# A change to a kernel

A Trainium2 kernel in raw Bass. Each change is traced through the code before it is run; then its result is given, and at the end why.

## The inputs

From the reference program:

~~~python
D_MODEL = 1024
BATCH = 1
SEQ = 512
DEPTH = 2
DEC_BATCH = 1
DEC_SEQ = 32
PAST_LEN = 256
CHUNK = 64
Q_BLOCK = 128
N_MEM = 256
MEM_HEADS = 4
MEM_HEAD = D_MODEL // MEM_HEADS
MEM_SCALE = MEM_HEAD ** -0.5
RG_WIDTH = D_MODEL // 4
RG_BLOCKS = 4
RG_BLOCK = RG_WIDTH // RG_BLOCKS
CONV_W = 4
LRU_C = 8.0
RW_HEADS = 4
RW_HEAD = 64
RW_WIDTH = RW_HEADS * RW_HEAD
RW_DECAY_LORA = 32
RW_A_LORA = 32
RW_G_LORA = 64
RW_IN = 3 * RW_WIDTH + RW_DECAY_LORA + RW_A_LORA + RW_G_LORA
RW_SPLITS = [RW_WIDTH, 2 * RW_WIDTH, 3 * RW_WIDTH, 3 * RW_WIDTH + RW_DECAY_LORA,
             3 * RW_WIDTH + RW_DECAY_LORA + RW_A_LORA]
GN_EPS = 64e-5
L2_EPS = 1e-12
MLA_HEADS = 8
QK_NOPE = 64
QK_ROPE = 32
V_HEAD = 64
Q_LORA = 256
KV_LORA = 128
MLA_IN = Q_LORA + KV_LORA + QK_ROPE
MLA_WIDTH = MLA_HEADS * V_HEAD
MLA_SCALE = (QK_NOPE + QK_ROPE) ** -0.5
ROPE_BASE = 10000.0
MIX_IN = 2 * RG_WIDTH + RW_IN + MLA_IN
MIX_SPLITS = [RG_WIDTH, 2 * RG_WIDTH, 2 * RG_WIDTH + RW_IN]
EPS = 1e-6
~~~

The reference program's inputs, by name, type and shape:

~~~text
x_prompt: float32 [1, 512, 1024]
x_sample: float32 [1, 32, 1024]
state_rg_conv: float32 [2, 1, 3, 256]
state_rg_h: float32 [2, 1, 256]
state_rw_shift: float32 [2, 1, 896]
state_rw_wkv: float32 [2, 1, 4, 64, 64]
cache_mla_ckv: float32 [2, 1, 256, 128]
cache_mla_krope: float32 [2, 1, 256, 32]
cache_mem_k: float32 [2, 1, 256, 4, 256]
cache_mem_v: float32 [2, 1, 256, 4, 256]
mem_prompt: float32 [1, 256, 1024]
norm_mix: float32 [2, 1024]
w_in: float32 [2, 1024, 1824]
rg_conv_w: float32 [2, 4, 256]
rg_conv_b: float32 [2, 256]
rg_wa: float32 [2, 4, 64, 64]
rg_ba: float32 [2, 256]
rg_wx: float32 [2, 4, 64, 64]
rg_bx: float32 [2, 256]
rg_lambda: float32 [2, 256]
rw_mu: float32 [2, 896]
rw_w0: float32 [2, 256]
rw_w2: float32 [2, 32, 256]
rw_a0: float32 [2, 256]
rw_a2: float32 [2, 32, 256]
rw_g2: float32 [2, 64, 256]
rw_k_k: float32 [2, 256]
rw_k_a: float32 [2, 256]
rw_r_k: float32 [2, 4, 64]
rw_gn_w: float32 [2, 256]
rw_gn_b: float32 [2, 256]
mla_q_norm: float32 [2, 256]
mla_kv_norm: float32 [2, 128]
mla_w_uq: float32 [2, 256, 8, 96]
mla_w_uk: float32 [2, 128, 8, 64]
mla_w_uv: float32 [2, 128, 8, 64]
w_out: float32 [2, 1024, 1024]
norm_mem: float32 [2, 1024]
norm_mem_kv: float32 [2, 1024]
mem_w_q: float32 [2, 1024, 4, 256]
mem_w_k: float32 [2, 1024, 4, 256]
mem_w_v: float32 [2, 1024, 4, 256]
mem_w_o: float32 [2, 4, 256, 1024]
norm_ffn: float32 [2, 1024]
ffn_w1: float32 [2, 1024, 4096]
ffn_w2: float32 [2, 4096, 1024]
norm_final: float32 [1024]
~~~

## The kernel

This version passes the check below. Parts that the changes do not touch are left out, as marked.

~~~python
import numpy as np
import concourse.bass as bass
from concourse import mybir
from contextlib import ExitStack
DEPTH, SEQ, DEC, PAST, D = 2, 512, 32, 256, 1024
T = SEQ + DEC
HALF = T // 2
KT = D // 128
MEM, MHEADS = 256, 4
RG_COLS, CONV = 2, 4
RGW = (CONV - 1) + SEQ + (CONV - 1) + DEC
XCW = RGW - (CONV - 1)
# ... lines 13 to 15 left out
CH = 64
# ... lines 17 to 20 left out
HEADS, NOPE, ROPE = 8, 64, 32
# ... lines 22 to 24 left out
KEYS = T + PAST
# ... lines 26 to 50 left out
for _name, _w in (("ident", 128), ("ones", 128), ("bones", 128), ("mask2", 256), ("lev", 7 * CH),
                  ("id64", CH), ("cos", T), ("sin", T), ("reset", FR), ("maskk", SEQ), ("g_final", 8)):
# ... lines 53 to 55 left out
IN = ["x6", "g0", "g1", "x2", "x3", "x0", "x1", "gate0", "gate1", "cq0", "cq1", "ckv", "x4", "x5", "kr"]
# ... lines 57 to 71 left out
def evac_value(layer, tile):
    eng = EVAC_ENGINE[STREAM[tile][0]]
    return eng, layer * EVAC_PER_LAYER[eng] + sum(
        EVAC_ENGINE[t[0]] == eng and t in EVACUATED for t in STREAM[:tile + 1])
OUTS = [("y_out", (128, 8, T)), ("last_out", (DEPTH, 128, 30)), ("wkv_out", (DEPTH, 128, 2, 2, 64)),
# ... lines 77 to 84 stand in the diff
        USES.append(("p", 5 * (_h + 1) + _b))
MUNITS = [(h, b) for h in range(MHEADS) for b in range(5)]
MEM_STEPS = [("", 0)] * 18
for _u, (_h, _b) in enumerate(MUNITS):
    MEM_STEPS += [("score", _u), ("turn", _u - 1) if _u else ("", 0),
                  ("weigh", 4 * (_h - 1) + _b) if _h and _b < 4 else ("", 0)] + [("", 0)] * (_b == 4)
MEM_STEPS += [("turn", len(MUNITS) - 1)] + [("weigh", 4 * MHEADS - 4 + _i) for _i in range(4)]
DIVIDES = {_i + 2: _n for _i, (_kind, _n) in enumerate(MEM_STEPS) if _kind == "score"}
def chunks_of(g):
    return (0, 1) if g < NG - 1 else (0,)
LANES = [list(range(0, NG - 1, 2)), [NG - 1] + list(range(1, NG - 1, 2))]
def lane_of(g):
    return int(g in LANES[1])
def _rec_steps():
    lanes = []
    for groups in LANES:
        lane = []
        for g in groups:
            lane += [("tokens", g, 0), ("score_l", g, 0), ("score_m", g, 0), ("merge", g, 0)]
            for b in range(1, LEVELS):
                lane += [("cross", g, b), ("merge", g, b)]
            lane += [("solve", g, 0), ("blocks", g, 0)] + [("state", g, c) for c in chunks_of(g)]
        lanes.append(lane)
    alone = len(lanes[1]) - len(lanes[0]) - 3
    lanes[1], first = lanes[1][alone:], lanes[1][:alone]
    slots = [("factor", 0, i) for i in range(FACTOR_STEPS)] + first
    for pair in zip(*lanes):
        slots += pair
    return slots + lanes[1][-3:], FACTOR_STEPS + alone
# ... lines 114 to 120 stand in the diff
    for i in range(len(REC_STEPS)):
        order += "r"
        if i < FACTOR_STEPS:
            order += ("", "aaa", "aaa", "a", "a")[i]
# ... lines 125 to 130 left out
    return order + "a" * (ATT_STEPS - order.count("a"))
TURNS = _turns()
PER_LAYER = {
# ... lines 134 to 139 left out
    "decay_cum": 1, "decay_exp": 1, "factors": 1,
    "tok_T": NG, "tok_out": NG, "score_l": NG, "score_l_out": NG, "score_m": NG, "score_m_out": NG,
    "cross": (LEVELS - 1) * NG, "cross_out": (LEVELS - 1) * NG, "merge": LEVELS * NG, "merge_out": LEVELS * NG,
    "mv": NG, "mv_out": NG, "solve": NG, "solve_out": NG, "blocks": NG, "blocks_out": NG,
# ... lines 144 to 151 stand in the diff
}
def build(nc, wall, lw_d, vec_d, cst_d, x_d, mem_d, mks_d, mvs_d, outs):
    F32, F32R = mybir.dt.float32, mybir.dt.float32r
    ALU = mybir.AluOpType
# ... lines 156 to 158 left out
    with ctx:
# ... lines 160 to 166 left out
        def carve(at, limit, **shapes):
            got = []
            for name, shape in shapes.items():
                col[name] = at
                got.append(place(name, at, (128,) + shape, F32)[(slice(None),) * (len(shape) + 1)])
# ... lines 172 to 176 left out
        xT, hT, ring, lw, vec, derv, cst, rs, stat, last_rows, mrs = carve(
            0, ARENA, xT=(8, T), hT=(8, T), ring=(RING, 8, 128), lw=(NLW,), vec=(DEPTH, NV), derv=(DEPTH, 12),
# ... lines 179 to 185 left out
        xs, kk, cq, ckv, kr, rg, gate, raw, ell, bneg, aq, ak, aP, aPT = carve(
# ... lines 187 to 199 left out
        S, = carve(col["end"], MIX, S=(3, 2, CH))
# ... lines 201 to 204 left out
        LG, MG, XX, P, TK, BK = ([a, b] for a, b in zip(ctx0, ctx1))
# ... lines 206 to 216 left out
        PS = ctx.enter_context(nc.psum_tensor("PS", [128, 8 * 512], F32))
        def C(name, a, b, rows=slice(0, 128)):
            return cst[rows, CST[name] + a:CST[name] + b]
        def V(l, name, i=0):
            return vec[:, l, VEC[name] + i:VEC[name] + i + 1]
        def W(name, a, b, rows=slice(0, 128)):
            return lw[rows, LW[name] + a:LW[name] + b]
        def bc(ap, n):
            return ap.unsqueeze(1).to_broadcast([ap.shape[0], n, ap.shape[-1]])
        def plain(ap):
            return ap.bitcast(F32)
        def pair(ap, n=2):
            return ap.rearrange("p (a b) -> p a b", a=n)
        ident, ones, bones = (C(n, 0, 128) for n in ("ident", "ones", "bones"))
        rows_of = [slice(0, 64), slice(64, 128)]
# ... lines 232 to 237 left out
        def bank(i, a=0, b=512):
            return PS[:, i * 512 + a:i * 512 + b]
# ... lines 240 to 253 left out
        before = dict(sq_ready=8, sq_added=7, rms_sum=1, rms_rstd=1)
        def at(l, name, i=1):
            return before.get(name, 0) + l * PER_LAYER[name] + i
        def tile_no(l, st, i=0):
            return l * NT + TILE[(st, i)]
        def wait_tile(e, l, st, i):
            e.wait_ge(pe_done, tile_no(l, st, i) + 1)
        def wait_evac(e, l, st, i):
# ... lines 262 to 290 stand in the diff
            mine = [step for step in REC_STEPS if step[0] == kind]
# ... lines 292 to 297 stand in the diff
            left = list(programs)
            while left:
                left = [p for p in left if next(p, "end") != "end"]
        def values_bank(l, i):
# ... lines 302 to 306 left out
        def _(e):
# ... lines 308 to 320 left out
            for k in range(8):
                e.wait_ge(y_ready, k + 1)
                e.dma_start(outs["y_out"][:, k, :], hT[:, k, :]).then_inc(stored["y"], 16)
            e.wait_ge(stored["y"], 16 * 8)
        @block.gpsimd
        def _(e):
# ... lines 327 to 336 left out
            for l in range(DEPTH):
# ... lines 338 to 345 left out
                e.tensor_copy(pair(last_rows[:, 26:30]), rh[:, :, SEQ - 1:T:DEC]).then_inc(s["rows_kept"], 1)
                for c, a in ((0, SEQ), (3, RGW - 3)):
                    e.tensor_copy(pair(last_rows[:, 14:26])[:, :, c:c + 3], rg[:, :, a:a + 3])
                wait_evac(e, l, "in", IN.index("x5"))
# ... lines 350 to 359 left out
                e.wait_ge(s["state_out"], at(l, "state_out", nth("state", NG - 1)))
# ... lines 361 to 387 left out
        def _(e):
            def mm(out, a, b, start=True, stop=True):
                return e.matmul(out, lhsT=a, rhs=b, start=start, stop=stop)
# ... lines 391 to 401 left out
            def beside_in(l, i):
                if i == 0:
                    rms(3 * l)
                elif i in (2, 3):
# ... lines 406 to 412 left out
                    rows = slice(32 * m, 32 * m + 32)
# ... lines 414 to 444 left out
            def dense_steps(l, st, group=None, h_from=0):
                for i in range(*((0, {"in": N_IN}.get(st, 8)) if group is None else (8 * group, 8 * group + 8))):
# ... lines 447 to 482 left out
                    if (st, i) == ("out", 1) and l == 0:
                        e.wait_ge(msq_added, 7)
                        mm(bank(6, 0, MEM), ones, msq[:, 0, :]).then_inc(mem_sum, 1)
# ... lines 486 to 490 left out
            for l in range(DEPTH):
                dense(l, "in", h_from=0)
                def part(out, a, b, start=True):
                    return e.matmul(out, lhsT=a, rhs=b, start=start, stop=True, skip_group_check=True)
                def tokens(g):
                    x, n = lane_of(g), 64 * len(chunks_of(g))
                    cols = slice(GRP * g, GRP * g + n)
                    e.wait_ge(s["factors"], at(l, "factors"))
                    i = LANES[x].index(g)
                    if i:
                        p = LANES[x][i - 1]
                        e.wait_ge(s["y_out"], at(l, "y_out", nth("state", p, chunks_of(p)[-1])))
                    for t in range(2):
                        e.transpose(bank(2 * x, 128 * t, 128 * t + 128)[0:n, :], xs[:, 4 + t, cols], ident)
                        e.transpose(bank(2 * x, 256 + 128 * t, 384 + 128 * t)[0:n, :], afr[:, 0, t, cols], ident)
                        e.transpose(bank(2 * x + 1, 128 * t, 128 * t + 128)[0:n, :], be[:, t, cols], ident)
                        last = e.transpose(bank(2 * x + 1, 256 + 128 * t, 384 + 128 * t)[0:n, :], ke[:, t, cols],
                                           ident)
                    last.then_inc(s["tok_T"], 1)
                def quads(g):
                    return [(h, c) for h, c in ((0, 0), (1, 1), (0, 1), (1, 0)) if c in chunks_of(g)]
                def score_l(g):
                    x = lane_of(g)
                    e.wait_ge(s["tok_out"], at(l, "tok_out", nth("tokens", g)))
                    for t in range(2):
                        for h, c in quads(g):
                            f = frames(g, c)
                            part(bank(2 * x + h, 128 * t, 128 * t + 128)[rows_of[c], :], bf[rows_of[h], t, f],
                                 afr[rows_of[h], :, t, f])
# ... lines 520 to 526 stand in the diff
                    x = lane_of(g)
                    e.wait_ge(s["score_l_out"], at(l, "score_l_out", nth("score_l", g)))
                    for t in range(2):
                        for h, c in quads(g):
                            f = frames(g, c)
                            last = part(bank(2 * x + h, 128 * t, 128 * t + 128)[rows_of[c], :], kf[rows_of[h], t, f],
                                        afr[rows_of[h], :, t, f])
                    last.then_inc(s["score_m"], 1)
                def cross(g, b):
                    x = lane_of(g)
                    e.wait_ge(s["merge_out"], at(l, "merge_out", nth("merge", g, b - 1)))
# ... lines 538 to 564 stand in the diff
                            for h in range(2):
                                for c in chunks_of(g):
                                    r, v = rows_of[c], 2 * t + h
                                    last = part(bank(2 * x + 1, 256 + 64 * v, 320 + 64 * v)[r, :],
                                                MG[x][r, 2 * h + t, 0:64], TK[x][r, 0, 64 * v:64 * v + 64])
                        last.then_inc(s["mv"], 1)
                def solve(g):
                    x = lane_of(g)
                    e.wait_ge(s["merge_out"], at(l, "merge_out", nth("merge", g, LEVELS - 1)))
                    e.wait_ge(s["mv_out"], at(l, "mv_out", nth("solve", g)))
                    for t in range(2):
                        for h in range(2):
                            for c in chunks_of(g):
                                r, v = rows_of[c], 2 * t + h
                                last = part(bank(2 * x, 128 * v, 128 * v + 128)[r, :], XX[x][r, 1, 2 * h + t, :],
                                            TK[x][r, 1:3, 64 * v:64 * v + 64])
                    last.then_inc(s["solve"], 1)
                def blocks(g):
                    x = lane_of(g)
                    e.wait_ge(s["solve_out"], at(l, "solve_out", nth("solve", g)))
                    WY = TK[x][:, 1:3, :].rearrange("p a (b n) -> p (a b) n", b=2)
                    for t in range(2):
                        for i, (h, c) in enumerate(quads(g)):
                            r, v, w = rows_of[c], 2 * t + h, 2 * h + t
                            o = bank(2 * x + c)[rows_of[h], :]
                            tok = [m[r, 64 * v:64 * v + 64] for m in (TK[x][:, 0, :], BK[x][:, 0, :], BK[x][:, 1, :])]
                            V, B, Ke = tok
                            part(o[:, 128 + 64 * t:192 + 64 * t], Ke, V, t == 0)
                            part(o[:, 64 * t:64 * t + 64], WY[r, v, 0:64], B, False)
                            part(o[:, 256 + 64 * t:320 + 64 * t], WY[r, v, 0:64], LG[x][r, w, 64:128], False)
                            part(o[:, 384 + 64 * t:448 + 64 * t], V, MG[x][r, w, 64:128], False)
                        for h, c in quads(g):
                            r, v, w = rows_of[c], 2 * t + h, 2 * h + t
# ... lines 598 to 602 left out
                def state(g, c):
                    x, n = lane_of(g), 2 * g + c
                    e.wait_ge(s["blocks_out"], at(l, "blocks_out", nth("blocks", g)))
                    if 0 < n < NCH - 1:
                        e.wait_ge(s["state_out"], at(l, "state_out", nth("state", (n - 1) // 2, (n - 1) % 2)))
# ... lines 608 to 616 left out
                def recurrence():
                    for kind, g, b in REC_STEPS:
# ... lines 619 to 624 left out
                        elif kind == "cross":
                            cross(g, b)
# ... lines 627 to 634 left out
                        yield
                    yield from group_norm()
                def group_norm():
# ... lines 638 to 640 left out
                    yield
# ... lines 642 to 644 left out
                    yield
                    e.wait_ge(s["gn_rstd"], at(l, "gn_rstd"))
                    for t in range(2):
                        last = halves(Q(t), W("low", 128 * t, 128 * t + 128, rows_of[1]), xs[64:128, 6, 0:T])
                    last.then_inc(s["g_out"], 1)
                    yield
                def project(n):
# ... lines 652 to 675 stand in the diff
                        nk = 128 * b + 128
                        mm(o[:, 0:nk], aq[0:MKD, h % 2, 128 * b:128 * b + 128],
                           ak[0:MKD, h % 2, 0:nk]).then_inc(s["a_score"], 1)
                    else:
                        mm(o[0:DEC, 0:KEYS - SEQ], aq[0:QKD, h % 2, SEQ:T],
                           ak[0:QKD, h % 2, SEQ:KEYS]).then_inc(s["a_score"], 1)
                def turn(u):
                    h, b = UNITS[u]
                    e.wait_ge(s["a_norm"], at(l, "a_norm", u + 1))
                    if u:
                        e.wait_ge(s["a_T_out"], at(l, "a_T_out", u))
                    if b < 4:
                        for j in range(b + 1):
                            last = e.transpose(bank(6, 128 * j, 128 * j + 128),
                                               aP[:, u % 2, 128 * j:128 * j + 128], ident)
                    else:
                        e.transpose(bank(6, 0, DEC)[0:DEC, :], aP[0:DEC, u % 2, 0:DEC], ident[0:DEC, 0:DEC])
                        for j in range(2):
                            last = e.transpose(bank(6, 128 * j + 128, 128 * j + 128 + DEC),
                                               aP[0:DEC, u % 2, DEC + 128 * j:DEC + 128 * j + 128],
                                               ident[0:DEC, 0:DEC])
                    last.then_inc(s["a_T"], 1)
                def weigh(u):
                    h, b = UNITS[u]
                    e.wait_ge(s["a_T_out"], at(l, "a_T_out", u + 1))
                    if u >= 1:
# ... lines 702 to 713 stand in the diff
                                      aPT[:, u % 2, 128 * j + 128:128 * j + 128 + DEC], False, j == 1)
# ... lines 715 to 721 stand in the diff
                        score(u)
                        if u:
                            turn(u - 1)
                        yield
                        if h + 1 < HEADS:
                            project(5 * (h + 1) + b)
                        if u >= 2:
                            weigh(u - 2)
                        yield
                    turn(len(UNITS) - 1)
                    weigh(len(UNITS) - 2)
                    yield
# ... lines 734 to 740 stand in the diff
                    src = ckv[:, 128 * n:128 * n + (128 if n < 4 else DEC)] if n < 5 else \
                        W("ckv", 128 * (n - 5), 128 * (n - 4))
                    wait_bank(e, l, ("v", n))
                    mm(bank(bank_of(("v", n)))[0:src.shape[-1], :], src, W("uv", 0, 512)).then_inc(s["v_mm"], 1)
# ... lines 745 to 750 left out
                def attention_mem():
                    for kind, n in MEM_STEPS:
                        if kind == "score":
# ... lines 754 to 761 left out
                            m = 128 if b < 4 else DEC
                            keys = mkp if b < 4 else mks
                            for j in range(2):
                                last = mm(bank(4 + u % 2, 0, MEM)[0:m, :], mq[:, 2 * h + j, 128 * b:128 * b + m],
# ... lines 766 to 796 left out
        def _(e):
            steps = 0
            def act(out, in_, f, **kw):
                return e.activation(out, in_, f, **kw)
# ... lines 801 to 805 left out
            def split(n):
# ... lines 807 to 809 left out
                act(wH[:, n % SPLIT], ring[:, n % RING], ACT.Copy).then_inc(w_hi, 1)
# ... lines 811 to 824 left out
            def scaled_hi(l, gain, k):
                act(hH[:, k, :], xT[:, k, :], ACT.Copy, scale=V(l, gain, k)).then_inc(s["h_hi"], 1)
            def mixed_hi(src, k):
                act(hH[:, k, :], src[:, k, :], ACT.Copy).then_inc(s["h_hi"], 1)
# ... lines 829 to 837 left out
            for l in range(DEPTH):
                for i in range(N_IN):
# ... lines 840 to 888 left out
                    elif i == 12:
                        wait_evac(e, l, "in", IN.index("ckv"))
                        act(lat_sq[:, 0:2, :], cq, ACT.Square)
                        act(lat_sq[:, 2, :], ckv, ACT.Square).then_inc(s["lat_sq"], 1)
# ... lines 893 to 897 left out
                def decays():
                    e.wait_ge(s["decay_cum"], at(l, "decay_cum"))
                    act(decay.rearrange("p n t -> p t n"),
                        Lc.rearrange("p t (n i) -> p t n i", i=CH)[:, :, :, CH - 1], ACT.Exp, scale=-1.0)
# ... lines 902 to 905 left out
                def tokens_out(g):
                    x, r = lane_of(g), live(g)
                    e.wait_ge(s["tok_T"], at(l, "tok_T", nth("tokens", g)))
                    act(TK[x][r, 0:2, :], pair(bank(2 * x))[r], ACT.Copy)
                    act(BK[x][r], pair(bank(2 * x + 1))[r], ACT.Copy).then_inc(s["tok_out"], 1)
# ... lines 911 to 920 stand in the diff
                    x, r = lane_of(g), live(g)
                    e.wait_ge(s["solve"], at(l, "solve", nth("solve", g)))
                    act(TK[x][r, 1:3, :], pair(bank(2 * x))[r], ACT.Copy).then_inc(s["solve_out"], 1)
                def recurrence():
                    for kind, g, b in REC_STEPS:
                        if kind == "factor" and b == 2:
# ... lines 927 to 933 left out
                        yield
                    yield from group_norm()
                def group_norm():
                    e.wait_ge(s["gn_mean"], at(l, "gn_mean"))
                    act(ell[:, :, 0:T], yrw[:, :, 0:T], ACT.Square).then_inc(s["gn_sq"], 1)
                    yield
# ... lines 940 to 944 left out
                    yield
                    yield
                    e.wait_ge(stored["wkv"], 32 * (l + 1))
                    split(tile_no(l, "out", 0))
                    split(tile_no(l, "out", 1))
                    yield
                def nope_out(n):
# ... lines 952 to 958 stand in the diff
                def keys_out(n):
# ... lines 960 to 967 stand in the diff
                    h, b = UNITS[u]
                    e.wait_ge(s["a_T"], at(l, "a_T", u + 1))
                    if b < 4:
                        last = act(aPT[:, u % 2, 0:128 * b + 128], bank(6, 0, 128 * b + 128), ACT.Copy)
                    else:
                        act(aPT[0:DEC, u % 2, 0:DEC], bank(6, 0, DEC)[0:DEC, :], ACT.Copy)
                        last = act(pair(aPT[:, u % 2, 128:384])[:, :, 0:DEC],
                                   pair(bank(6, 128, 384))[:, :, 0:DEC], ACT.Copy)
                    last.then_inc(s["a_T_out"], 1)
                def head_out(u):
                    h, b = UNITS[u]
# ... lines 979 to 988 stand in the diff
                        n, nk = (128, 128 * b + 128) if b < 4 else (DEC, KEYS - SEQ)
                        e.wait_ge(s["a_max"], at(l, "a_max", u + 1))
                        act(aP[0:n, u % 2, 0:nk], bank(bank_of(("s", u)), 0, nk)[0:n, :], ACT.Exp, scale=MLA_SCALE,
                            bias=stat[0:n, 18 + u % 2:19 + u % 2],
                            accum_out=stat[0:n, 20 + u % 2:21 + u % 2]).then_inc(s["a_exp"], 1)
                        if u:
# ... lines 995 to 1001 stand in the diff
                    turned_out(len(UNITS) - 1)
                    head_out(len(UNITS) - 2)
# ... lines 1004 to 1010 stand in the diff
                    if j == 5:
                        e.wait_ge(s["rg_done"], at(l, "rg_done"))
                    n = DEC if j == 4 else 128
                    e.wait_ge(s["v_mm"], at(l, "v_mm", j + 1))
                    act(values(j)[0:n, :], bank(bank_of(("v", j)))[0:n, :], ACT.Copy).then_inc(s["v_out"], 1)
# ... lines 1016 to 1018 left out
                e.wait_ge(s["a_o"], at(l, "a_o", 40))
                for k in range(8):
                    mixed_hi(hT if k >= 2 else rgo, k)
                for i in range(8):
# ... lines 1023 to 1033 left out
                    if i == 5:
                        e.wait_ge(s["mem_scaled"], at(l, "mem_scaled"))
                        act(memH[:, :, :], mem32, ACT.Copy).then_inc(s["mem_hi"], 1)
                    wait_evac(e, l, "out", i)
                    square(3 * l + 1, i)
                for st in ("mk", "mv"):
                    for i in range(8):
# ... lines 1041 to 1050 left out
                        if st == "mk":
                            act(mkp[:, i, :], bank(2 * (tile_no(l, st, i) % 2), 0, 256),
                                ACT.Copy).then_inc(evac["act"], 1)
                        else:
                            o = values_bank(l, i) * 512
                            act(mvp[:, :, 128 * i - 128:128 * i + 128], pair(PS[:, o:o + 1024])[:, :, 0:256],
                                ACT.Copy).then_inc(evac["act"], 1)
# ... lines 1058 to 1063 left out
                def attention_mem():
                    for kind, n in MEM_STEPS:
# ... lines 1066 to 1071 left out
                        elif kind == "turn":
# ... lines 1073 to 1075 left out
                            act(mPT[:, h % 2, :, 128 * b:128 * b + m], pair(bank(6, 0, 256))[:, :, 0:m],
                                ACT.Copy).then_inc(s["m_T_out"], 1)
                        elif kind == "weigh":
                            a, b = ((0, SEQ), (SEQ, T))[n % 2]
                            e.wait_ge(s["m_pv"], at(l, "m_pv", n + 1))
                            act(oT[:, n // 2, a:b], bank(7, 0, b - a), ACT.Copy).then_inc(s["m_o"], 1)
# ... lines 1082 to 1115 left out
        def _(e):
# ... lines 1117 to 1171 left out
            for l in range(DEPTH):
# ... lines 1173 to 1178 left out
                for i, name in enumerate(IN):
# ... lines 1180 to 1184 left out
                    if name[0] == "x":
                        tt(raw[:, t, 1:1 + SEQ], ps[:, 0:SEQ], rs[:, 0:SEQ], ALU.mult)
                        tt(raw[:, t, 2 + SEQ:RWW], ps[:, SEQ:T], rs[:, SEQ:T], ALU.mult).then_inc(evac["dve"], 1)
# ... lines 1188 to 1203 left out
                    elif name == "ckv":
                        tt(ckv, ps, rs, ALU.mult).then_inc(evac["dve"], 1)
                    elif name == "kr":
                        tt(kr[rope, :], ps[rope, :], C("cos", 0, T, rope), ALU.mult)
                        tt(aq[rope, 0, :], ps[swap, :], C("sin", 0, T, swap), ALU.mult).then_inc(evac["dve"], 1)
# ... lines 1209 to 1213 left out
                    else:
                        tt(rg[:, t, 3:3 + SEQ], ps[:, 0:SEQ], rs[:, 0:SEQ], ALU.mult)
                        tt(rg[:, t, 6 + SEQ:RGW], ps[:, SEQ:T], rs[:, SEQ:T], ALU.mult).then_inc(evac["dve"], 1)
# ... lines 1217 to 1265 left out
                    elif i == 12:
# ... lines 1267 to 1271 left out
                        stt(ckv, ckv, V(l, "kv_norm"), lat_r[:, 1, :], ALU.mult, ALU.mult).then_inc(s["ckv_n"], 1)
# ... lines 1273 to 1281 left out
                def decay_sums(i):
                    if i == 0:
                        for t in range(2):
                            ins = e.tensor_tensor_scan(Lc[:, t, :], C("reset", 0, FR), ell[:, t, :], 0.0, ALU.mult,
# ... lines 1286 to 1289 left out
                    by_chunk = lambda m: m.rearrange("p t (n i) -> p (t n) i", i=CH)
                    end = by_chunk(Lc)[:, :, CH - 1:CH].to_broadcast([128, 2 * NCH, CH])
# ... lines 1292 to 1300 left out
                    tt(bf, bneg, bf, ALU.mult)
                    tt(afr[:, 1, :, :], xs[:, 0:2, :], afr[:, 1, :, :], ALU.mult).then_inc(s["factors"], 1)
                def score_l_out(g):
                    x, r = lane_of(g), live(g)
# ... lines 1305 to 1321 stand in the diff
                    e.wait_ge(s["solve"], at(l, "solve", nth("solve", g)))
                    n = len(chunks_of(g))
                    d = decay[:, 2 * g:2 * g + n, :].rearrange("p c t -> p (c t)")
                    link(tt(P[x][:, 0:2 * n, :], bc(C("id64", 0, CH), 2 * n),
                            d.unsqueeze(2).to_broadcast([128, 2 * n, CH]), ALU.mult))
                def blocks_out(g):
                    x, n = lane_of(g), len(chunks_of(g))
                    e.wait_ge(s["blocks"], at(l, "blocks", nth("blocks", g)))
                    AD, rp = halves_of(XX[x])
                    tt(XX[x][:, 0, 0:2 * n, :].rearrange("p (c t) n -> p c (t n)", t=2), two_banks(x, 0, 128)[:, 0:n, :],
                       P[x][:, 0:2 * n, :].rearrange("p (c t) n -> p c (t n)", t=2), ALU.add)
                    for c in chunks_of(g):
                        ins = tt(rp[:, c, :, :], pair(bank(2 * x + c, 256, 384)), afr[:, 1, :, frames(g, c)], ALU.add)
                    ins.then_inc(s["blocks_out"], 1)
                def states_out(g, c):
                    x, n = lane_of(g), 2 * g + c
                    e.wait_ge(s["state_mm"], at(l, "state_mm", nth("state", g, c)))
                    m = min(CH, T - CH * n)
                    e.tensor_copy(S[:, 2 if n == NCH - 1 else (n + 1) % 2, :, :], pair(bank(2 * x + c, 128, 256))).then_inc(s["state_out"], 1)
                    e.tensor_copy(yrw[:, :, CH * n:CH * n + m], pair(bank(2 * x + c, 384, 512))[:, :, 0:m])\
                        .then_inc(s["y_out"], 1)
                def recurrence():
                    for kind, g, b in REC_STEPS:
# ... lines 1345 to 1359 left out
                        yield
                    yield from group_norm()
                def group_norm():
# ... lines 1363 to 1366 left out
                    yield
                    yield
# ... lines 1369 to 1375 left out
                    for t in range(2):
                        ins = tt(hT[:, 2 + t, :], Q(t), yrw[:, t, 0:T], ALU.mult)
                    ins.then_inc(s["rw_y"], 1)
                    yield
                    split(tile_no(l, "out", 0))
                    split(tile_no(l, "out", 1))
                    yield
                def queries_out(n):
# ... lines 1384 to 1390 stand in the diff
                    tt(q[rope, :], ps[rope, :], C("cos", a, b, rope), ALU.mult)
                    tt(rs[rope, a:b], ps[swap, :], C("sin", a, b, swap), ALU.mult).then_inc(s["q_read"], 1)
                    e.wait_ge(s["q_read"], at(l, "q_read", i))
                    tt(q[rope, :], q[rope, :], rs[rope, a:b], ALU.add).then_inc(s["q_out"], 1)
# ... lines 1395 to 1405 left out
                def size(b):
                    return (128, 128 * b + 128) if b < 4 else (DEC, KEYS - SEQ)
                def attention():
                    for j in range(2):
                        e.tensor_copy(ak[rope, j, 0:T], kr[rope, :])
# ... lines 1411 to 1423 stand in the diff
                    yield
                weave(recurrence(), attention())
                for k in range(8):
                    mixed_lo(l, 8, hT if k >= 2 else rgo, k)
# ... lines 1428 to 1501 left out
            for k in range(8):
                stt(hT[:, k, :], xT[:, k, :], C("g_final", k, k + 1), rs, ALU.mult, ALU.mult).then_inc(y_ready, 1)
# ... lines 1504 to 1508 left out
def _constants(norm_final):
    f = np.float32
    c = np.zeros((128, NCST), f)
    def put(name, a, rows=slice(0, 128)):
# ... lines 1513 to 1515 left out
    same = row // CH == col // CH
# ... lines 1517 to 1540 left out
def kernel(**inputs):
# ... lines 1542 to 1546 left out
    def rows(m):
# ... lines 1548 to 1555 left out
    def put(name, at, m, r=slice(0, 128)):
# ... lines 1557 to 1615 left out
    last = o["last_out"]
# ... lines 1617 to 1623 left out
    ckv = o["ckv_out"].transpose(0, 2, 1)[:, None]
# ... lines 1625 to 1630 left out
~~~

## The check

Each version is built for the chip and then run in the instruction-level simulator with its race detector on. The run must end, and the outputs must be finite and agree with the reference within bounds. A version can fail by a data race, a semaphore race, a deadlock, NaN or inf, wrong values, a read of memory that it has not written, or a refusal by the build. The simulator fills memory that was never written with NaN and refuses most reads of bytes that still belong to an earlier tile.

## Change 1, to the kernel above

~~~diff
--- before.py
+++ after.py
@@ -77,8 +77,9 @@
         ("ckv_out", (DEPTH, 128, T)), ("kr_out", (DEPTH, ROPE, T)),
         ("memk_out", (DEPTH, 128, 8, MEM)), ("memv_out", (DEPTH, 128, 2, D))]
 UNITS = [(h, b) for h in range(HEADS) for b in range(5)]
-PIECES = [(0, 256), (256, 512), (512, T)]
-USES = [("v", j) for j in range(5)] + [("p", 3), ("p", 4), ("v", 5), ("v", 6), ("p", 0), ("p", 1), ("p", 2)]
+PIECES = [(0, T // 2), (T // 2, T), (0, T // 2), (T // 2, T), (T, KEYS)]
+USES = [("v", j) for j in range(5)] + [("p", p) for p in (2, 3, 4)] + [("v", 5), ("v", 6), ("p", 0), ("p", 1)]
+FIRST = len(USES)
 for _u, (_h, _b) in enumerate(UNITS):
     USES.append(("s", _u))
     if _h + 1 < HEADS:
@@ -114,7 +115,7 @@
 LEVELS = 6
 FACTOR_STEPS = 5
 REC_STEPS, ALONE = _rec_steps()
-ATT_STEPS = 3 + 2 * len(UNITS) + 1
+ATT_STEPS = 2 + 2 * len(UNITS) + 1
 NORM_STEPS = 4
 def _turns():
     order = ""
@@ -144,8 +145,8 @@
     "state_mm": NCH, "state_out": NCH, "y_out": NCH,
     "gn_sum": 4, "gn_mean": 1, "gn_sq": 1, "gn_rstd": 1, "g_out": 1, "rw_y": 1,
     "lat_sq": 1, "lat_sum": 1, "lat_rstd": 1, "cq_n": 1, "ckv_n": 1, "kr_ready": 1,
-    "v_mm": 7, "v_out": 7, "q_mm": 3 * HEADS, "q_read": 3 * HEADS, "nope_out": 3 * HEADS, "q_out": 3 * HEADS, "k_mm": 2 * HEADS,
-    "k_out": 2 * HEADS,
+    "v_mm": 7, "v_out": 7, "q_mm": 2 * HEADS, "q_read": 2 * HEADS, "nope_out": 2 * HEADS, "q_out": 2 * HEADS, "k_mm": 3 * HEADS,
+    "k_out": 3 * HEADS,
     "a_score": 40, "a_max": 40, "a_exp": 40, "a_norm": 40, "a_T": 40, "a_T_out": 40, "a_pv": 40, "a_o": 40,
     "m_score": 20, "m_max": 20, "m_exp": 20, "m_norm": 20, "m_T": 20, "m_T_out": 20, "m_pv": 16, "m_o": 16,
     "mem_scaled": 1, "mem_hi": 1, "memn": 1, "hid_sq": 32, "hid_hi": 32, "hid_lo": 32,
@@ -262,29 +263,34 @@
             eng, v = evac_value(l, TILE[(st, i)])
             e.wait_ge(evac[eng], v)
         def bank_of(use):
-            return 4 + USES.index(use) % 2
+            i = USES.index(use)
+            return 4 + (i % 2 if i < FIRST else use[0] == "p")
         def values(j):
             return av[:, (j + 2) % 7, :]
         def wait_bank(e, l, use):
-            i = USES.index(use)
-            if i < 2:
+            same = [u for u in USES[:USES.index(use)] if bank_of(u) == bank_of(use)]
+            if not same:
                 return
-            kind, n = USES[i - 2]
+            kind, n = same[-1]
             if kind == "v":
                 e.wait_ge(s["v_out"], at(l, "v_out", n + 1))
             elif kind == "s":
                 e.wait_ge(s["a_exp"], at(l, "a_exp", n + 1))
-            elif n % 5 < 3:
-                e.wait_ge(s["q_read"], at(l, "q_read", 3 * (n // 5) + n % 5 + 1))
-                e.wait_ge(s["nope_out"], at(l, "nope_out", 3 * (n // 5) + n % 5 + 1))
+            elif n % 5 < 2:
+                e.wait_ge(s["q_read"], at(l, "q_read", 2 * (n // 5) + n % 5 + 1))
+                e.wait_ge(s["nope_out"], at(l, "nope_out", 2 * (n // 5) + n % 5 + 1))
             else:
-                e.wait_ge(s["k_out"], at(l, "k_out", 2 * (n // 5) + n % 5 - 2))
+                e.wait_ge(s["k_out"], at(l, "k_out", 3 * (n // 5) + n % 5 - 1))
         def weave(recurrence, attention):
             for turn in TURNS:
                 next(recurrence if turn == "r" else attention, None)
             for program in (recurrence, attention):
                 for _ in program:
                     pass
+        def weighed(n):
+            return bank(5, 384, 384 + n)
+        def crossed(x, a=0, b=256):
+            return bank(7, 256 * x + a, 256 * x + b)
         def two_banks(x, a, b, rows=slice(0, 128)):
             return PS[rows, 1024 * x:1024 * x + 1024].rearrange("p (h n) -> p h n", h=2)[:, :, a:b]
         def nth(kind, g, b=0):
@@ -292,6 +298,8 @@
             return mine.index((kind, g, b)) + 1
         def live(g):
             return slice(0, 64 * len(chunks_of(g)))
+        def far(g):
+            return slice(0, 128) if len(chunks_of(g)) == 2 else rows_of[1]
         def frames(g, c):
             return slice(GRP * g + CH * c, GRP * g + CH * c + CH)
         def in_turn(*programs):
@@ -520,7 +528,7 @@
                     for t in range(2):
                         for h, c in quads(g):
                             f = frames(g, c)
-                            last = part(bank(2 * x + h, 256 + 64 * t, 320 + 64 * t)[rows_of[c], :],
+                            last = part(bank(2 * x + h, 256 + 64 * t, 320 + 64 * t)[rows_of[1 - c], :],
                                         afr[rows_of[h], 0, t, f], bf[rows_of[h], t, f])
                     last.then_inc(s["score_l"], 1)
                 def score_m(g):
@@ -538,27 +546,31 @@
                     for w in range(4):
                         for c in chunks_of(g):
                             r = rows_of[c]
-                            last = part(bank(2 * x + 1, 64 * w, 64 * w + 64)[r, :], LG[x][r, w, 0:64],
+                            last = part(crossed(x, 64 * w, 64 * w + 64)[rows_of[1 - c], :], LG[x][r, w, 0:64],
                                         XX[x][r, 0, w, :])
                     last.then_inc(s["cross"], 1)
                 def merge(g, b):
                     x = lane_of(g)
                     if b == 0:
                         e.wait_ge(s["score_m_out"], at(l, "score_m_out", nth("score_m", g)))
+                        for c in range(2):
+                            q = rows_of[1 - c]
+                            unit = ident[q, CH * (1 - c):CH * (1 - c) + CH], bc(C("id64", 0, CH, q), 4)
+                            part(pair(bank(2 * x, 0, 256), 4)[rows_of[c]], *unit)
+                            part(pair(bank(2 * x + 1, 0, 256), 4)[q], *unit)
                         for c in chunks_of(g):
-                            r = rows_of[c]
-                            unit = ident[r, CH * c:CH * c + CH]
-                            part(pair(bank(2 * x), 8)[r], unit, bc(C("id64", 0, CH, r), 8))
-                            part(bank(2 * x, 0, 256)[r, :], unit, P[x][r].rearrange("p a b -> p (a b)"), False)
+                            q = rows_of[1 - c]
+                            part(bank(2 * x, 0, 256)[rows_of[c], :], ident[q, CH * (1 - c):CH * (1 - c) + CH],
+                                 P[x][q].rearrange("p a b -> p (a b)"), False)
                     else:
                         e.wait_ge(s["cross_out"], at(l, "cross_out", nth("cross", g, b)))
                     for w in range(4):
                         for c in chunks_of(g):
-                            r = rows_of[c]
+                            r, q = rows_of[c], rows_of[1 - c]
                             if 0 < b < LEVELS - 1:
-                                part(bank(2 * x, 64 * w, 64 * w + 64)[r, :], XX[x][r, 1, w, :], P[x][r, w, :], False)
-                            last = part(bank(2 * x, 256 + 64 * w, 320 + 64 * w)[r, :], P[x][r, w, :],
-                                        XX[x][r, 1, w, :] if b else C("id64", 0, CH, r), False)
+                                part(bank(2 * x, 64 * w, 64 * w + 64)[r, :], XX[x][q, 1, w, :], P[x][q, w, :], False)
+                            last = part(bank(2 * x + 1, 64 * w, 64 * w + 64)[q, :], P[x][q, w, :],
+                                        XX[x][q, 1, w, :] if b else C("id64", 0, CH, q), False)
                     last.then_inc(s["merge"], 1)
                     if b == LEVELS - 1:
                         for t in range(2):
@@ -652,24 +664,21 @@
                     h, p = n // 5, n % 5
                     wait_bank(e, l, ("p", n))
                     o = bank(bank_of(("p", n)))
-                    if p < 3:
-                        a, b = PIECES[p]
+                    a, b = PIECES[p]
+                    if p < 2:
                         for k in range(2):
                             last = mm(o[:, 0:b - a], W("uq", (k * HEADS + h) * 128, (k * HEADS + h + 1) * 128),
                                       cq[:, k, a:b], k == 0, k == 1)
                         last.then_inc(s["q_mm"], 1)
-                    elif p == 3:
-                        mm(o[0:64, :], W("uk", 64 * h, 64 * h + 64), ckv[:, 0:SEQ]).then_inc(s["k_mm"], 1)
                     else:
-                        mm(o[0:64, 0:DEC], W("uk", 64 * h, 64 * h + 64), ckv[:, SEQ:T])
-                        mm(o[0:64, DEC:DEC + PAST], W("uk", 64 * h, 64 * h + 64),
-                           W("ckv", 0, PAST)).then_inc(s["k_mm"], 1)
+                        mm(o[0:64, 0:b - a], W("uk", 64 * h, 64 * h + 64),
+                           ckv[:, a:b] if p < 4 else W("ckv", 0, PAST)).then_inc(s["k_mm"], 1)
                 def score(u):
                     h, b = UNITS[u]
                     if b == 0:
-                        e.wait_ge(s["q_out"], at(l, "q_out", 3 * h + 3))
-                        e.wait_ge(s["nope_out"], at(l, "nope_out", 3 * h + 3))
-                        e.wait_ge(s["k_out"], at(l, "k_out", 2 * h + 2))
+                        e.wait_ge(s["q_out"], at(l, "q_out", 2 * h + 2))
+                        e.wait_ge(s["nope_out"], at(l, "nope_out", 2 * h + 2))
+                        e.wait_ge(s["k_out"], at(l, "k_out", 3 * h + 3))
                     wait_bank(e, l, ("s", u))
                     o = bank(bank_of(("s", u)))
                     if b < 4:
@@ -702,12 +711,12 @@
                         e.wait_ge(s["a_o"], at(l, "a_o", u))
                     rows = rows_of[h % 2]
                     if b < 4:
-                        o = bank(7, 0, 128)[rows, :]
+                        o = weighed(128)[rows, :]
                         for j in range(b + 1):
                             last = mm(o, values(j)[:, 64 * h:64 * h + 64], aPT[:, u % 2, 128 * j:128 * j + 128],
                                       j == 0, j == b)
                     else:
-                        o = bank(7, 0, DEC)[rows, :]
+                        o = weighed(DEC)[rows, :]
                         mm(o, values(4)[0:DEC, 64 * h:64 * h + 64], aPT[0:DEC, u % 2, 0:DEC], True, False)
                         for j in range(2):
                             last = mm(o, values(5 + j)[:, 64 * h:64 * h + 64],
@@ -715,7 +724,7 @@
                     last.then_inc(s["a_pv"], 1)
                 def attention():
                     e.wait_ge(s["cq_n"], at(l, "cq_n"))
-                    for p in range(3):
+                    for p in range(2):
                         project(p)
                         yield
                     for u, (h, b) in enumerate(UNITS):
@@ -734,7 +743,7 @@
                     weigh(len(UNITS) - 1)
                 e.wait_ge(s["ckv_n"], at(l, "ckv_n"))
                 e.wait_ge(s["bonus"], at(l, "bonus", 2))
-                for kind, n in USES[:9]:
+                for kind, n in USES[:FIRST - 2]:
                     if kind == "p":
                         project(n)
                         continue
@@ -911,10 +920,14 @@
                 def merged_out(g, b):
                     x, r = lane_of(g), live(g)
                     e.wait_ge(s["merge"], at(l, "merge", nth("merge", g, b)))
-                    i = b == LEVELS - 1
-                    act(XX[x][r, i:2, :, :].rearrange("p a b n -> p (a b) n"),
-                        pair(bank(2 * x, 256 * i, 512), 8 - 4 * i)[r], ACT.Copy).then_inc(s["merge_out"], 1)
-                    if i:
+                    if b < LEVELS - 1:
+                        act(XX[x].rearrange("p a b n -> p a (b n)"), two_banks(x, 0, 256), ACT.Copy)\
+                            .then_inc(s["merge_out"], 1)
+                    else:
+                        for c in chunks_of(g):
+                            last = act(XX[x][rows_of[c], 1, :, :], pair(bank(2 * x + 1, 0, 256), 4)[rows_of[1 - c]],
+                                       ACT.Copy)
+                        last.then_inc(s["merge_out"], 1)
                         e.wait_ge(s["mv"], at(l, "mv", nth("solve", g)))
                         act(TK[x][r, 2, :], bank(2 * x + 1, 256, 512)[r, :], ACT.Copy).then_inc(s["mv_out"], 1)
                 def solved_out(g):
@@ -952,7 +965,7 @@
                     h, p = n // 5, n % 5
                     if h >= 2:
                         e.wait_ge(s["a_score"], at(l, "a_score", 5 * (h - 1)))
-                    e.wait_ge(s["q_mm"], at(l, "q_mm", 3 * h + p + 1))
+                    e.wait_ge(s["q_mm"], at(l, "q_mm", 2 * h + p + 1))
                     a, b = PIECES[p]
                     act(aq[0:64, h % 2, a:b], bank(bank_of(("p", n)), 0, b - a)[0:64, :],
                         ACT.Copy).then_inc(s["nope_out"], 1)
@@ -960,8 +973,8 @@
                     h = n // 5
                     if h >= 2:
                         e.wait_ge(s["a_score"], at(l, "a_score", 5 * (h - 1)))
-                    e.wait_ge(s["k_mm"], at(l, "k_mm", 2 * h + n % 5 - 2))
-                    a, b = (0, SEQ) if n % 5 == 3 else (SEQ, KEYS)
+                    e.wait_ge(s["k_mm"], at(l, "k_mm", 3 * h + n % 5 - 1))
+                    a, b = PIECES[n % 5]
                     act(ak[0:64, h % 2, a:b], bank(bank_of(("p", n)), 0, b - a)[0:64, :],
                         ACT.Copy).then_inc(s["k_out"], 1)
                 def turned_out(u):
@@ -979,10 +992,10 @@
                     n = 128 if b < 4 else DEC
                     e.wait_ge(s["a_pv"], at(l, "a_pv", u + 1))
                     rows = rows_of[h % 2]
-                    act(hT[rows, 4 + h // 2, 128 * b:128 * b + n], bank(7, 0, n)[rows, :],
+                    act(hT[rows, 4 + h // 2, 128 * b:128 * b + n], weighed(n)[rows, :],
                         ACT.Copy).then_inc(s["a_o"], 1)
                 def attention():
-                    for p in range(3):
+                    for p in range(2):
                         nope_out(p)
                         yield
                     for u, (h, b) in enumerate(UNITS):
@@ -995,7 +1008,7 @@
                             turned_out(u - 1)
                         yield
                         if h + 1 < HEADS:
-                            (nope_out if b < 3 else keys_out)(5 * (h + 1) + b)
+                            (nope_out if b < 2 else keys_out)(5 * (h + 1) + b)
                         if u >= 2:
                             head_out(u - 2)
                         yield
@@ -1004,7 +1017,7 @@
                     yield
                     head_out(len(UNITS) - 1)
                 e.wait_ge(s["rows_kept"], at(l, "rows_kept", 2))
-                for kind, j in USES[:9]:
+                for kind, j in USES[:FIRST - 2]:
                     if kind == "p":
                         keys_out(j)
                         continue
@@ -1305,17 +1318,18 @@
                     e.wait_ge(s["score_l"], at(l, "score_l", nth("score_l", g)))
                     tt(pair(LG[x].rearrange("p a n -> p (a n)"))[r], two_banks(x, 0, 256, r),
                        bc(C("mask2", 0, 256, r), 2)[:, :, :], ALU.mult)
-                    tt(pair(P[x].rearrange("p a n -> p (a n)"))[r], two_banks(x, 256, 384, r),
-                       bc(C("lev", 0, 128, r), 2), ALU.mult).then_inc(s["score_l_out"], 1)
+                    q = far(g)
+                    tt(pair(P[x].rearrange("p a n -> p (a n)"))[q], two_banks(x, 256, 384, q),
+                       bc(C("lev", 0, 128, q), 2), ALU.mult).then_inc(s["score_l_out"], 1)
                 def score_m_out(g):
                     x, r = lane_of(g), live(g)
                     e.wait_ge(s["score_m"], at(l, "score_m", nth("score_m", g)))
                     tt(pair(MG[x].rearrange("p a n -> p (a n)"))[r], two_banks(x, 0, 256, r),
                        bc(C("mask2", 0, 256, r), 2), ALU.mult).then_inc(s["score_m_out"], 1)
                 def cross_out(g, b):
-                    x, r = lane_of(g), live(g)
+                    x, r = lane_of(g), far(g)
                     e.wait_ge(s["cross"], at(l, "cross", nth("cross", g, b)))
-                    tt(P[x][r], pair(bank(2 * x + 1, 0, 256), 4)[r], bc(C("lev", CH * b + CH, CH * b + 2 * CH, r), 4),
+                    tt(P[x][r], pair(crossed(x), 4)[r], bc(C("lev", CH * b + CH, CH * b + 2 * CH, r), 4),
                        ALU.mult).then_inc(s["cross_out"], 1)
                 def diagonals(g):
                     x = lane_of(g)
@@ -1384,7 +1398,7 @@
                     h, p = n // 5, n % 5
                     if h >= 2:
                         e.wait_ge(s["a_score"], at(l, "a_score", 5 * (h - 1)))
-                    i = 3 * h + p + 1
+                    i = 2 * h + p + 1
                     e.wait_ge(s["q_mm"], at(l, "q_mm", i))
                     a, b = PIECES[p]
                     q, ps = aq[:, h % 2, a:b], bank(bank_of(("p", n)), 0, b - a)
@@ -1411,13 +1425,13 @@
                         e.tensor_copy(ak[rope, j, T:KEYS], W("kr", 0, PAST, rope))
                         e.tensor_copy(aq[chunk_rows, j, :], C("cos", 0, T, chunk_rows))
                         e.tensor_copy(ak[chunk_rows, j, 0:SEQ], C("maskk", 0, SEQ, chunk_rows))
-                    for p in range(3):
+                    for p in range(2):
                         queries_out(p)
                         yield
                     for u, (h, b) in enumerate(UNITS):
                         maximum(u, "a", *size(b), MLA_SCALE, bank_of(("s", u)))
                         yield
-                        if h + 1 < HEADS and b < 3:
+                        if h + 1 < HEADS and b < 2:
                             queries_out(5 * (h + 1) + b)
                         normalise(u, "a", aP, *size(b))
                         yield
~~~

### Trace

1. Hunks in order.
- `PIECES` becomes two 272-column query pieces and three key pieces (272, 272, 256); `USES` is reordered; `FIRST` = 12.
- `ATT_STEPS` 84 to 83; `PER_LAYER` q counts 16, k counts 24.
- `bank_of`: alternating below `FIRST`, then scores in bank 4 and projections in bank 5; `wait_bank` waits on the last use of the same bank.
- New `weighed` (bank 5, columns 384 on), `crossed` (bank 7, 256 columns per lane), `far`.
- `score_l`: second product goes to `rows_of[1 - c]`.
- `cross` writes `crossed(x)`; `merge` uses banks 2x and 2x+1 with swapped halves.
- `project`, `score`, `weigh`, `attention`, first loop `USES[:FIRST - 2]` on TensorE.
- ScalarE: `merged_out`, `nope_out`, `keys_out`, `head_out`, loops.
- VectorE: `score_l_out`, `cross_out`, `queries_out`, loops.

2. `bank_of`. Indices 0 to 11 are v0..v4, p2, p3, p4, v5, v6, p0, p1, in banks 4,5,4,5,4,5,4,5,4,5,4,5. From index 12, `4 + (use[0] == "p")` gives 4 for a score and 5 for a projection. `USES[:10]` ends at v6, and `attention` then issues p0 and p1, which matches the list.

3. Semaphore counts. For a key piece n = 5h+p, p = 2..4, `3 * h + n % 5 - 1` gives 3h+1..3h+3; head 0 gives 1, 2, 3 and head 7 ends at 24 = `3 * HEADS`. Query pieces give 2h+1, 2h+2, ending at 16. `score` at b = 0 waits for 2h+2 and 3h+3, the last of each head. s0 waits through `wait_bank` on p0 (q_read 1, nope_out 1); p5 waits on p1 (value 2); s1 waits `a_exp` 1. Every engine has two prologue yields and two per unit, plus one on TensorE and ScalarE: 2+80+1 = 83. The counts agree.

4. Shapes. Projection outputs are at most 272 columns, inside one bank. `ak` columns 0:272, 272:544, 544:800 cover `KEYS` = 800; `W("ckv", 0, PAST)` is 256 wide, as is `(T, KEYS)`. `weighed(128)` spans 384:512 of bank 5, disjoint from 0:272.

5. Does bank 5 now have two unordered engines? TensorE writes it in `project` and `weigh`; ScalarE reads it in `nope_out`/`keys_out` and `head_out`; VectorE reads it in `queries_out`. The Trainium skill, PSUM — Partial Sum Buffer, states that two engines in the same bank and quadrant collide even at disjoint columns, reads included, so disjoint addresses do not close the question.

6. Trip u = 2 (h 0, b 2). TensorE: `project(7)`, then `weigh(0)`. `project(7)` waits on p6 (q_read 4, nope_out 4), writes `o[0:64, 0:272]` of bank 5 and raises `k_mm` to 4. `weigh(0)` waits only `a_T_out` ≥ 1; the `a_o` wait needs u ≥ 1. `turned_out(0)` ran on ScalarE in trip 1, and TensorE already waited for that value in `turn(1)`. So `weigh(0)` writes `weighed(128)[rows_of[0], :]`, partitions 0:64 of bank 5, right after the projection. ScalarE's `keys_out(7)` waits `k_mm` ≥ 4 and reads `bank(5, 0, 272)[0:64, :]`. Nothing makes `weigh(0)` wait for `k_out` 4, and nothing makes `keys_out(7)` wait for `a_pv` 1. A TensorE write and a ScalarE read share bank 5, quadrants 0 and 1, with no order. Before the change `weigh` wrote bank 7, which no projection used.

7. Trip u = 3. `project(8)` waits `k_out` 4, from `keys_out(7)`. ScalarE issues `head_out(0)` after that, and it reads columns 384:512 on partitions 0:64. Between them TensorE waits `a_exp` 3 in `score(3)` and `a_T_out` 2 in `turn(2)`, both raised earlier in trip 2 on ScalarE, and `a_norm` 3 from VectorE. None covers `a_o` 1, so `project(8)` writing `o[0:64]` and `head_out(0)` are also unordered. Written bits: `weigh` starts its group with `j == 0` after both matmuls of a query projection have issued on the same engine, so no sum is cut.

8. Trip u = 5 (h 1, b 0). `project(10)` writes 128 partitions; `queries_out(10)` on VectorE reads `ps[rope, :]` and `ps[swap, :]` after `q_mm` 5; `weigh(3)` waits `a_T_out` 4 and `a_o` 3, not `q_read`. Unit 3 is head 0, rows 0:64, so it meets `nope_out(10)` on 0:64 again. The definitions of `rope` and `swap` are left out. In the last head no projection is issued, and `weigh`/`head_out` are ordered by `a_pv` and `a_o`.

9. Bank 7. `crossed(0)` is 0:256 and `crossed(1)` is 256:512. `REC_STEPS` interleaves the lanes, so `cross` of lane 1 follows lane 0's step. It waits only `merge_out` of its own group, while VectorE's `cross_out` of lane 0 reads `pair(crossed(0), 4)` on 128 partitions. That is a second TensorE-write, VectorE-read pair in one bank; whether the two lanes' cross steps coincide in time depends on the offset `alone` and on attention waits in between. The start flag of each `part` clears bits only; these products do not accumulate.

10. `merge` at b = 0. The loop over `range(2)` seeds identity into bank 2x rows c and bank 2x+1 rows q, both halves, so the whole-partition copy `two_banks(x, 0, 256)` in `merged_out` reads written columns even for the one-chunk group. Operands start at q for both inputs. Row tile q = 64:128 writes bank 2x rows 0:64 and bank 2x+1 rows 64:128; row tile 0:64 writes the other quadrants, so tiles share banks only on different quadrants. `cross` no longer uses bank 2x+1, so its starts cannot clear the open merge sums; the `mv` starts come after the last level.

11. Swapped halves. `score_l` writes chunk c's product at rows 1−c; `far(g)` reads 0:128, or 64:128 for the single chunk c = 0. `P[x][q]` is therefore written before `merge` reads it. `cross` reads `XX[x][r, 0]` at rows c, copied from bank 2x rows c; `XX[x][q, 1]` comes from bank 2x+1 rows q. At the last level `XX[x][rows_of[c], 1]` takes rows 1−c, restoring what `solve` reads. The `lev` constant must be equal on both halves; its construction is left out.

12. Weighing. Counts, shapes and initialisation hold on the printed lines. The bank 7 pair of step 9 is possible and may come earlier. The bank 5 pairs of steps 6 to 8 are unordered on every schedule, first at u = 2 of layer 0. The run is expected to stop on a PSUM bank conflict reported as a data race; a pass would need a detector that compares addresses only.

Verdict before the run: it fails with a data race (chance of passing: 27 in 100).

### Result

The version failed with a data race.

~~~text
PsumBankConflict: PSUM bank conflict (core 0): Activation READ(PS) and the earlier PE WRITE(PS) both use PSUM bank 5, partitions 0-31, and nothing orders them: the earlier instruction is PE instruction #778 and engine Activation is only synchronized with PE instructions through #777.
Prior Instruction I-1720 :  PE Matmult wait:S[a_T_out]>=1 out=[dt.float32@PS_set+2944:[[4096, 64], [1, 128]]] in=[dt.float32@aPT_77_set:[[1024, 128], [1, 128]], dt.float32@av_78_set+1024:[[3584, 128], [1, 64]]] start_tensor_calc=True stop_tensor_calc=True tile_size=(128, 64) tile_position=(0, 0)  update:S[a_pv]++1
Current Instruction I-16371 : ACT Activation wait:S[k_mm]>=4 out=[dt.float32@ak_75_set+800:[[1600, 64], [1, 272]]] in=[dt.float32@PS_set+2560:[[4096, 64], [1, 272]], 0, 1, 0] func=ActivationFunctionType.Copy  update:S[k_out]++1
~~~

## Trying a fix

Step 6 found this fault: PE #778 is `weigh(0)`, and the Activation read is `keys_out(7)` in bank 5. A repair must put weighings into `USES`, covering step 7 too. Bank 7 (step 9) and the `mv` products beside `merged_out` in bank 2x+1 need waits likewise.

~~~diff
--- before.py
+++ after.py
@@ -85,4 +85,7 @@
     if _h + 1 < HEADS:
         USES.append(("p", 5 * (_h + 1) + _b))
+    if _u >= 2:
+        USES.append(("w", _u - 2))
+USES += [("w", len(UNITS) - 2), ("w", len(UNITS) - 1)]
 MUNITS = [(h, b) for h in range(MHEADS) for b in range(5)]
 MEM_STEPS = [("", 0)] * 18
@@ -265,5 +268,5 @@
         def bank_of(use):
             i = USES.index(use)
-            return 4 + (i % 2 if i < FIRST else use[0] == "p")
+            return 4 + (i % 2 if i < FIRST else use[0] != "s")
         def values(j):
             return av[:, (j + 2) % 7, :]
@@ -277,4 +280,6 @@
             elif kind == "s":
                 e.wait_ge(s["a_exp"], at(l, "a_exp", n + 1))
+            elif kind == "w":
+                e.wait_ge(s["a_o"], at(l, "a_o", n + 1))
             elif n % 5 < 2:
                 e.wait_ge(s["q_read"], at(l, "q_read", 2 * (n // 5) + n % 5 + 1))
@@ -544,4 +549,7 @@
                     x = lane_of(g)
                     e.wait_ge(s["merge_out"], at(l, "merge_out", nth("merge", g, b - 1)))
+                    earlier = nth("cross", g, b) - 1
+                    if earlier:
+                        e.wait_ge(s["cross_out"], at(l, "cross_out", earlier))
                     for w in range(4):
                         for c in chunks_of(g):
@@ -574,4 +582,5 @@
                     last.then_inc(s["merge"], 1)
                     if b == LEVELS - 1:
+                        e.wait_ge(s["merge_out"], at(l, "merge_out", nth("merge", g, b)))
                         for t in range(2):
                             for h in range(2):
@@ -708,6 +717,5 @@
                     h, b = UNITS[u]
                     e.wait_ge(s["a_T_out"], at(l, "a_T_out", u + 1))
-                    if u >= 1:
-                        e.wait_ge(s["a_o"], at(l, "a_o", u))
+                    wait_bank(e, l, ("w", u))
                     rows = rows_of[h % 2]
                     if b < 4:
~~~

`weigh(0)` now waits for `k_out` 4 and `project(8)` for `a_o` 1; later pairs follow the same list. Each `cross` waits for the preceding `cross_out`, and `mv` for its `merge_out`. Every awaited step comes earlier in the shared turn order or earlier within the same turn, so a deadlock is unlikely. What remains is the left-out code: another user of bank 7 or of `USES`, or a `lev` constant that differs between halves. A pass is more likely than not. Chance of passing: 77 in 100.

The patched version passed the check.

The pass confirms that the three added orders build, end and satisfy the detector with right values; the patched version was not run on a chip. It does not show that each hunk is needed, since none ran alone. It cures the fault and gives up overlap of `weigh`, `cross` and `mv` with the readers. "must put weighings into `USES`" is too strong: direct waits would do. `if earlier:` exempts a layer's first `cross`.

## Why change 1 failed

The rule comes from the Trainium skill, PSUM — Partial Sum Buffer, and the message agrees: two engines in one bank and quadrant need an order even at disjoint columns. By that page a trn2 chip would raise `PSUM_COLLISION` if the two overlap, and the read could return wrong keys. Before the change bank 7 kept `weigh` apart from the projections.

The trace in hindsight. Step 6 decided it, with step 5's rule. Step 3 is wrong in one detail: it gives the closing `yield` to TensorE and ScalarE only, but VectorE's `attention` ends with one too, so all three engines have 83. The result settles step 12's doubts: for this pair the detector compares bank and partitions, not addresses, and bank 5 is reported before bank 7. Step 9 names the wrong direction. `_rec_steps` runs lane 1 three steps behind lane 0, so lane 0's `merge`, which waits for that group's `cross_out`, always stands between a `cross` of lane 0 and the next `cross` of lane 1. A `cross` of lane 0 can follow a `cross` of lane 1 with no such `merge` between, and then only a wait elsewhere could order it after lane 1's `cross_out`. The patched version closes that pair, since each `cross` but a layer's first waits for the previous `cross_out`; whether the pair fails alone was not run. Step 7's pair is closed there by the `a_o` wait in `wait_bank`, also not run alone. Step 10 checked only the written bits of the `mv` matmuls and missed another unordered pair: at the last level TensorE writes `bank(2 * x + 1, 256 + 64 * v, 320 + 64 * v)` right after raising `merge`, while `merged_out` waits only on `merge` and now reads `bank(2 * x + 1, 0, 256)`. The patched version makes the `mv` matmuls wait for that level's `merge_out`; no run tested this alone. Step 8 rested on the left-out `rope` and `swap`, step 11 on the left-out `lev`, and step 7's `a_norm` order on the left-out VectorE `normalise`.

To carry over. When a change moves a matmul output into spare columns of a PSUM bank already in use, list every TensorE write and every ScalarE or VectorE access to that bank and quadrant, and find a semaphore wait, or a chain of waits, that orders each pair of different engines. Disjoint columns give no protection.
